# Two-layer encoder with gated linear attention, spatial gating and convolutional feed-forward

A Trainium2 kernel in raw Bass, and a series of changes to it. Each change is traced through the code, then its result is given.

The kernel runs `DEPTH` = 2 layers over activations held in SBUF, with weights streamed by the sync engine into four slab buffers. The scalar and gpsimd engines split each slab into a high and a low part, and the tensor engine multiplies the pairs with three matmuls per product into four `acc` PSUM banks. Smaller results such as token sums, gates, cumulative decays, states and scores pass through four `side` banks, assigned by a name's index in `SIDE` modulo 4. Many intermediate tensors share `arena`, cut into slots of 512 columns that several names reuse at different times. Ordering comes from explicit semaphores, most of whose expected values grow with the layer index `L`.

## The inputs

The reference program's inputs, by name, type and shape:

~~~text
x: float32 [1, 512, 1024]
g_mix: float32 [2, 1024]
w_in: float32 [2, 1024, 2592]
w_s: float32 [2, 4, 128, 128]
b_s: float32 [2, 4, 128]
ln_g: float32 [2, 4, 128]
ln_b: float32 [2, 4, 128]
w_gate_f: float32 [2, 16, 256]
b_gate_f: float32 [2, 256]
w_gate_b: float32 [2, 16, 256]
b_gate_b: float32 [2, 256]
g_gla: float32 [2, 4, 128]
w_out: float32 [2, 1024, 1024]
g_ffn: float32 [2, 1024]
w_up: float32 [2, 1024, 5632]
conv_w: float32 [2, 3, 5632]
conv_b: float32 [2, 5632]
w_down: float32 [2, 2816, 1024]
g_final: float32 [1024]
~~~

## The kernel

This version passes the check below. Parts that the changes do not touch are left out, as marked.

~~~python
from contextlib import ExitStack
import concourse.bass as bass
from concourse import mybir
F32 = mybir.dt.float32
F32R = mybir.dt.float32r
U32 = mybir.dt.uint32
ALU = mybir.AluOpType
ACT = mybir.ActivationFunctionType
P = 128
D, S, DEPTH = 1024, 512, 2
KT = D // P
CH = S // P
HEADS, DK = 4, 64
RANK = 16
DFF = 2816
FT = DFF // P
FULL_PARTS = 2
LAST_TILES = FT - FULL_PARTS * KT
EPS = 1e-6
RING = 4
SLAB = KT * P
N_K, N_Q, N_VB, N_VA, N_U, N_G, N_OUT = 0, 2, 4, 8, 12, 16, 20
N_FFN = N_OUT + KT
PART = 3 * KT
N_LAST = N_FFN + FULL_PARTS * PART
NS = N_LAST + 2 * LAST_TILES + KT
assert NS % RING == 0 and N_FFN % RING == 0 and N_LAST % RING == 0 and LAST_TILES % 2 == 0
SIDE = (["sum", "rankT", "spread"] + [f"z{t}" for t in range(4)] + [f"cum{t}" for t in range(4)]
        + [f"tail{c}" for c in range(4)] + ["keys0", "keys1"] + [f"state{s}" for s in range(3)]
        + [f"score_{d}{h}" for h in range(4) for d in "fb"] + [f"o{h}" for h in range(4)]
        + ["mix0", "mix1", "osum", "mix2", "mix3"] + [f"ospread{h}" for h in range(4)]
        + ["ffn_sum", "ffn_spread"])
NSIDE = len(SIDE)
def encoder(nc, xT, slabs, rank_w, gate_w, spatial_w, spatial_b, ln_gb, gains, gla_gain, conv, consts, outT):
    with ExitStack() as ctx:
        def sb(name, shape, dt=F32):
            return ctx.enter_context(nc.sbuf_tensor(name, shape, dt))
        def sem(name):
            return ctx.enter_context(nc.semaphore(name))
# ... lines 40 to 44 left out
        with nc.sbuf_tensor("u", [P, 4 * S], F32) as u:
            pass
        feat2_hi = sb("feat2_hi", [P, 4 * S], F32R)
        with nc.sbuf_tensor("va", [P, 4 * S], F32) as va:
# ... lines 49 to 58 left out
        RW = KT * 2 * RANK
# ... lines 60 to 67 left out
        consts_sb = sb("consts_sb", [P, 5 * P])
        ones_r = sb("ones_r", [P, P], F32R)
        ones = ones_r[:, :].bitcast(F32)
        eps = sb("eps", [P, 1])
        std = sb("std", [P, CH])
        rstd = sb("rstd", [P, CH])
        decay = sb("decay", [P, 4 * CH])
        bn = sb("bn", [P, 16 * 6])
        mv = sb("mv", [P, 16 * 2])
        ln_std = sb("ln_std", [P, 16])
        ln_rstd = sb("ln_rstd", [P, 16])
        o_std = sb("o_std", [P, 16])
        o_rstd = sb("o_rstd", [P, 16])
        o_rstd_parts = sb("o_rstd_parts", [P, 2 * 16], F32R)
        ident, upto, since, after, before = (consts_sb[:, i * P:(i + 1) * P] for i in range(5))
        def slot(i, n=1):
            return arena[:, i * S:(i + n) * S]
        kT, qT = [slot(0), slot(1)], [slot(2), slot(3)]
        A = [slot(h) for h in range(4)]
        la = [slot(4 + t) for t in range(4)]
        kend = la
        osq = la
        softplus = [slot(12 + t) for t in range(4)]
        qd = [slot(8 + t) for t in range(4)]
        diag = slot(11)
        odiag = [[part[:, h * S:(h + 1) * S] for h in range(4)] for part in (feat2_hi, feat2_lo)]
        ki = [slot(12 + t) for t in range(4)]
# ... lines 95 to 99 left out
        YW = S + 2
# ... lines 101 to 103 left out
        acc = [ctx.enter_context(nc.psum_tensor(f"acc{i}", [P, S], F32)) for i in range(RING)]
        side_banks = [ctx.enter_context(nc.psum_tensor(f"side{i}", [P, S], F32)) for i in range(RING)]
        side_at = {name: i for i, name in enumerate(SIDE)}
        def side(name):
            return side_banks[side_at[name] % RING]
        def featT(hi, k):
            if k < 4:
                return (feat_hi if hi else feat_lo)[:, k * S:(k + 1) * S]
            return (feat2_hi if hi else feat2_lo)[:, (k - 4) * S:(k - 3) * S]
        def rank_part(lo):
            return rank_split[:, 0:2 * RW].rearrange("p (k two r) -> p k two r", k=KT, two=2)[:, :, lo, :]
        def rank_of(L):
            return rank_raw[:, bass.ds(L * RW, RW)].rearrange("p (k r) -> p k r", k=KT)
        def xg_out(m):
            return slot(12 + m)
        x_loaded = [sem(f"x_loaded{i}") for i in range(4)]
        gains_loaded, par_loaded = sem("gains_loaded"), sem("par_loaded")
        rank_loaded, vec_loaded = sem("rank_loaded"), sem("vec_loaded")
        raw_loaded = [sem(f"raw_loaded{i}") for i in range(RING)]
        hi_done, lo_done = sem("hi_done"), sem("lo_done")
        group_used = sem("group_used")
        acc_ready = sem("acc_ready")
        side_ready = sem("side_ready")
        ones_set, setup_done = sem("ones_set"), sem("setup_done")
        rank_hi_done, rank_lo_done = sem("rank_hi_done"), sem("rank_lo_done")
        xg_hi_done, xg_ready = sem("xg_hi_done"), sem("xg_ready")
        sq_done, ssq_added = sem("sq_done"), sem("ssq_added")
        std_done, rstd_done = sem("std_done"), sem("rstd_done")
        diag_done, rstdT_done = sem("diag_done"), sem("rstdT_done")
        kT_done, qT_done = sem("kT_done"), sem("qT_done")
        rankT_done = sem("rankT_done")
        softplus_done, la_done = sem("softplus_done"), sem("la_done")
        cum_exp_done = sem("cum_exp_done")
        qk_done = sem("qk_done")
        vb_done = sem("vb_done")
        tail_done, kend_done = sem("tail_done"), sem("kend_done")
        state_done = sem("state_done")
        va_gelu = sem("va_gelu")
        bn_done, mv_done = sem("bn_done"), sem("mv_done")
        ln_std_done, ln_rstd_done = sem("ln_std_done"), sem("ln_rstd_done")
        vhat_done, vn_done = sem("vhat_done"), sem("vn_done")
        u_lin, u_gelu = sem("u_lin"), sem("u_gelu")
# ... lines 146 to 158 left out
        NF = KT + FT
        NX = 4 * KT
        NY = 2 * FT
        def on_its_own(eng):
            eng.sem_inc(waits_passed, 1)
        block = ctx.enter_context(nc.Block())
        @block.sync
        def _(sp):
            def load_slab(L, q, j):
                sp.wait_ge(lo_done, L * NS + q * RING + (j + 1))
                sp.dma_start(w_raw[:, j * SLAB:(j + 1) * SLAB],
                             slabs[bass.ds(L * NS + q * RING + j, 1), :, :].rearrange("o p n -> (o p) n")
                             ).then_inc(raw_loaded[j], 16)
            with sp.Fori(0, DEPTH) as L:
                for j in range(RING):
                    load_slab(L, 0, j)
                with sp.If(L < 1):
                    sp.dma_start(rank_raw[:, :], rank_w).then_inc(rank_loaded, 16)
                    sp.dma_start(consts_sb[:, :], consts).then_inc(vec_loaded, 16)
                    sp.dma_start(gla_sb[:, :], gla_gain).then_inc(vec_loaded, 16)
                    sp.dma_start(conv_sb[:, :], conv).then_inc(vec_loaded, 16)
                for dst, src in (
                        (gate_sb[:, :], gate_w[bass.ds(L, 1), :, :].rearrange("o p n -> (o p) n")),
                        (spatial_sb[:, :], spatial_w[bass.ds(L, 1), :, :].rearrange("o p n -> (o p) n")),
                        (spatial_b_sb[:, :], spatial_b[bass.ds(L, 1), :].broadcast_to([P, HEADS * P])),
                        (ln_sb[:, :], ln_gb[bass.ds(L, 1), :].broadcast_to([P, 2 * HEADS * P]))):
                    sp.dma_start(dst, src).then_inc(par_loaded, 16)
                with sp.Fori(1, NS // RING) as q:
                    for j in range(RING):
                        load_slab(L, q, j)
            for m in range(KT):
                sp.wait_ge(final_done, m + 1)
                sp.dma_start(outT[m * P:(m + 1) * P, :], xg_out(m)).then_inc(out_stored, 16)
            sp.wait_ge(out_stored, 16 * KT)
        @block.gpsimd
        def _(pool):
            pool.memset(ones, 1.0).then_inc(ones_set, 1)
            pool.memset(rank_split[:, 2 * RW:2 * RW + P - 4 * RANK].bitcast(F32), 0.0).then_inc(setup_done, 1)
            pool.memset(eps[:, :], EPS).then_inc(lo_done, RING)
            with pool.Fori(0, DEPTH * NS // RING) as q:
                for j in range(RING):
                    w = slice(j * SLAB, (j + 1) * SLAB)
                    pool.wait_ge(hi_done, q * RING + (j + 1))
                    pool.tensor_tensor(w_lo[:, w], w_raw[:, w], w_hi[:, w].bitcast(F32),
                                       ALU.subtract).then_inc(lo_done, 1)
        @block.scalar
        def _(act):
            def split_hi(n, j):
                w = slice(j * SLAB, (j + 1) * SLAB)
                act.activation(w_hi[:, w], w_raw[:, w], ACT.Copy).then_inc(hi_done, 1)
            def split_after(L, n):
                j = n % RING if isinstance(n, int) else None
                split_next(L, n, j)
            def split_next(L, n, j):
                act.wait_ge(raw_loaded[j], 16 * (L * (NS // RING)) + 16 * (n // RING + 2))
                split_hi(n, j)
            def gain_hi(m, r):
                act.activation(xg_hi[:, bass.ds(m * S, S)], x[:, bass.ds(m * S, S)], ACT.Copy,
                               scale=gains_sb[:, bass.ds(r * KT + m, 1)]).then_inc(xg_hi_done, 1)
            def square(m, r, buffer):
                act.activation(sq[buffer], x[:, bass.ds(m * S, S)], ACT.Square).then_inc(sq_done, 1)
            def emit(m, j, r, x_count, square_first):
                act.wait_ge(*x_count)
                on_its_own(act)
                for step in ("square", "gain") if square_first else ("gain", "square"):
                    if step == "gain":
                        gain_hi(m, r)
                    else:
                        act.wait_ge(ssq_added, r * (KT + 1) + m)
                        on_its_own(act)
                        square(m, r, j % 2)
            def root(L, name, done, count, r_ap, scale, n):
                act.wait_ge(side_ready, count)
                act.activation(r_ap, side(name)[:, 0:n], ACT.Sqrt, bias=eps[:, 0:1], scale=scale).then_inc(done, 1)
            act.dma_start(gains_sb[:, :], gains).then_inc(gains_loaded, 16)
            for c in range(4):
                rows = xT[c * 2 * P:(c + 1) * 2 * P, :].rearrange("(k p) s -> p k s", p=P)
                act.dma_start(x[:, c * 2 * S:(c + 1) * 2 * S].rearrange("p (k s) -> p k s", k=2),
                              rows).then_inc(x_loaded[c], 16)
            act.wait_ge(ones_set, 1)
            act.activation(std[:, 0:1], ones[:, 0:1], ACT.Copy)
            act.wait_ge(gains_loaded, 16)
            for c in range(4):
                act.wait_ge(x_loaded[c], 16)
                gain_hi(2 * c, 0)
                gain_hi(2 * c + 1, 0)
# ... lines 245 to 249 left out
            with act.Fori(0, DEPTH) as L:
                def acc_at(n):
                    act.wait_ge(acc_ready, L * NS + n)
                def side_wait(name):
                    act.wait_ge(side_ready, L * NSIDE + (side_at[name] + 1))
                act.wait_ge(rank_loaded, 16)
                act.activation(rank_part(0), rank_of(L), ACT.Copy).then_inc(rank_hi_done, 1)
                acc_at(1)
                split_after(L, 0)
                acc_at(2)
                split_after(L, 1)
                root(L, "sum", std_done, L * NSIDE + 1, std[:, :], 1.0 / D, CH)
                side_wait("spread")
                act.activation(rstdT[:, :], side("spread")[:, :], ACT.Copy).then_inc(rstdT_done, 1)
                acc_at(3)
                split_after(L, 2)
                for t in range(CH):
                    side_wait(f"z{t}")
                    act.activation(softplus[t], side(f"z{t}")[:, :], ACT.Abs).then_inc(softplus_done, 1)
                    act.wait_ge(softplus_done, L * 12 + (2 * t + 1))
                    act.activation(softplus[t], softplus[t], ACT.Exp, scale=-1.0).then_inc(softplus_done, 1)
                acc_at(4)
                split_after(L, 3)
                for t in range(CH):
                    act.wait_ge(softplus_done, L * 12 + (2 * t + 2))
                    act.activation(softplus[t], softplus[t], ACT.Ln, bias=ones[:, 0:1]).then_inc(softplus_done, 1)
                act.wait_ge(group_used, L * 6 + 1)
                split_after(L, 4)
                act.wait_ge(group_used, L * 6 + 2)
                split_after(L, 5)
                for t in range(4):
                    side_wait(f"cum{t}")
                    cum = side(f"cum{t}")
                    act.wait_ge(la_done, L * 4 + 4)
                    act.activation(qd[t], cum[:, :], ACT.Exp, scale=1.0 / 16).then_inc(cum_exp_done, 1)
                    act.activation(ki[t], cum[:, :], ACT.Exp, scale=-1.0 / 16).then_inc(cum_exp_done, 1)
                    edge = P - 1 if t < 2 else 0
                    act.activation(decay[:, t * CH:(t + 1) * CH],
                                   cum[:, :].rearrange("p (c i) -> p c i", c=CH)[:, :, edge],
                                   ACT.Exp, scale=1.0 / 16).then_inc(cum_exp_done, 1)
                act.wait_ge(group_used, L * 6 + 3)
                split_after(L, 6)
                for t in range(CH):
                    acc_at(N_VB + t + 1)
                    if t == CH - 1:
                        split_after(L, 7)
                    act.activation(vb[t], acc[t][:, :], ACT.Copy, scale=rstd[:, t:t + 1]).then_inc(vb_done, 1)
                for c in range(CH):
                    side_wait(f"tail{c}")
                    act.activation(kend[c], side(f"tail{c}")[:, :], ACT.Exp, scale=1.0 / 16).then_inc(tail_done, 1)
                act.wait_ge(group_used, L * 6 + 4)
                split_after(L, 8)
                act.wait_ge(group_used, L * 6 + 5)
                split_after(L, 9)
                act.wait_ge(group_used, L * 6 + 6)
                split_after(L, 10)
                for t in range(CH):
# ... lines 307 to 309 left out
                    act.activation(va[:, t * S:(t + 1) * S], acc[t][:, :], ACT.Gelu,
                                   scale=rstd[:, t:t + 1]).then_inc(va_gelu, 1)
                def copy_score(h):
                    side_wait(f"score_f{h}")
                    act.activation(A[h], side(f"score_f{h}")[:, :], ACT.Copy).then_inc(score_copied, 1)
                def gelu_u(h):
                    act.wait_ge(u_lin, L * 4 + (h + 1))
                    uh = u[:, h * S:(h + 1) * S]
                    act.activation(uh, uh, ACT.Gelu).then_inc(u_gelu, 1)
                def square_o(h):
                    side_wait(f"o{h}")
                    act.activation(osq[h], side(f"o{h}")[:, :], ACT.Square).then_inc(osq_done, 1)
                acc_at(N_U + 1)
# ... lines 323 to 325 left out
                act.activation(ln_std[:, :], mv[:, :].rearrange("p (a b) -> p a b", b=2)[:, :, 1], ACT.Sqrt,
                               bias=eps[:, 0:1]).then_inc(ln_std_done, 1)
                gelu_u(0)
                acc_at(N_U + 2)
# ... lines 330 to 344 left out
                def hi_of(count, src, k):
                    act.wait_ge(*count)
                    act.activation(featT(True, k), src, ACT.Copy).then_inc(feat_hi_done, 1)
                def silu_g(h):
                    act.wait_ge(g_lin, L * 4 + (h + 1))
                    act.activation(g[h], g[h], ACT.Silu).then_inc(g_silu, 1)
# ... lines 351 to 425 left out
        def _(dve):
            def gain_lo(m, r):
                w = bass.ds(m * S, S)
                dve.wait_ge(xg_hi_done, r * KT + m + 1)
                dve.scalar_tensor_tensor(out=xg_lo[:, w], in0=x[:, w], scalar=gains_sb[:, bass.ds(r * KT + m, 1)],
                                         in1=xg_hi[:, w].bitcast(F32), op0=ALU.mult,
                                         op1=ALU.subtract).then_inc(xg_ready, 1)
            def add_square(m, r, buffer):
                dve.wait_ge(sq_done, r * KT + m + 1)
                dve.wait_ge(ssq_added, r * (KT + 1) + m + 1)
                dve.tensor_tensor(ssq[:, :], ssq[:, :], sq[buffer], ALU.add).then_inc(ssq_added, 1)
            def token_scale(r):
                dve.wait_ge(std_done, r + 1)
                dve.reciprocal(rstd[:, :], std[:, :]).then_inc(rstd_done, 1)
                dve.wait_ge(rstd_done, r + 1)
                dve.tensor_tensor(diag.rearrange("p (c i) -> p c i", c=CH),
                                  ident.unsqueeze(1).broadcast_to([P, CH, P]),
                                  rstd[:, :].unsqueeze(2).broadcast_to([P, CH, P]), ALU.mult).then_inc(diag_done, 1)
                dve.memset(ssq[:, :], 0.0).then_inc(ssq_added, 1)
            dve.memset(ssq[:, :], 0.0).then_inc(ssq_added, 1)
            dve.memset(rankT[4 * RANK:4 * RANK + 1, :], 1.0).then_inc(setup_done, 1)
            dve.sem_inc(x_done, RING)
            dve.wait_ge(gains_loaded, 16)
            for half in (range(0, KT // 2), range(KT // 2, KT)):
                for m in half:
                    gain_lo(m, 0)
                for m in half:
                    add_square(m, 0, m)
            with dve.Fori(0, DEPTH) as L:
                def acc_at(n):
                    dve.wait_ge(acc_ready, L * NS + n)
                def side_wait(name):
                    dve.wait_ge(side_ready, L * NSIDE + (side_at[name] + 1))
                dve.wait_ge(rank_hi_done, L + 1)
                dve.tensor_tensor(rank_part(1), rank_of(L), rank_part(0).bitcast(F32),
                                  ALU.subtract).then_inc(rank_lo_done, 1)
                dve.wait_ge(vec_loaded, 3 * 16)
                token_scale(L * 2)
                dve.wait_ge(rstdT_done, L * 2 + 1)
                side_wait("rankT")
                dve.tensor_tensor(rankT[0:4 * RANK, :], side("rankT")[0:4 * RANK, :], rstdT[0:4 * RANK, :],
                                  ALU.mult).then_inc(rankT_done, 1)
                for t in range(2):
                    acc_at(N_K + t + 1)
                    dve.tensor_tensor(kT[t], acc[t][:, :], rstdT[:, :], ALU.mult).then_inc(kT_done, 1)
                for t in range(2):
                    acc_at(N_Q + t + 1)
                    dve.scalar_tensor_tensor(out=qT[t], in0=acc[2 + t][:, :], scalar=DK ** -0.5, in1=rstdT[:, :],
                                             op0=ALU.mult, op1=ALU.mult).then_inc(qT_done, 1)
                for t in range(CH):
                    dve.wait_ge(softplus_done, L * 12 + (8 + t + 1))
                    dve.scalar_tensor_tensor(out=la[t], in0=side(f"z{t}")[:, :], scalar=0.0, in1=softplus[t],
                                             op0=ALU.min, op1=ALU.subtract).then_inc(la_done, 1)
                dve.wait_ge(qT_done, L * 2 + 2)
                for t in range(4):
                    dve.wait_ge(cum_exp_done, L * 12 + (3 * t + 2))
                    dve.tensor_tensor(qd[t], qd[t], qT[t % 2], ALU.mult).then_inc(qk_done, 1)
                    dve.tensor_tensor(ki[t], ki[t], kT[t % 2], ALU.mult).then_inc(qk_done, 1)
                for c in range(CH):
                    side_wait(f"keys{c // 2}")
                    dve.wait_ge(tail_done, L * 4 + (c + 1))
                    ke = kend[c].rearrange("p (d n) -> p d n", d=2)
                    keys = side(f"keys{c // 2}")[:, (c % 2) * 256:(c % 2 + 1) * 256]
                    dve.tensor_tensor(ke, ke, keys.unsqueeze(1).broadcast_to([P, 2, 256]),
                                      ALU.mult).then_inc(kend_done, 1)
                side_wait("state0")
                dve.wait_ge(cum_exp_done, L * 12 + 12)
                dve.tensor_copy(state[:, 0, :, :, :].rearrange("p d r e -> p (d r e)"),
                                side("state0")[:, :]).then_inc(state_done, 1)
                for s in range(1, 3):
                    side_wait(f"state{s}")
                    dve.wait_ge(state_done, L * 9 + (1 + 4 * (s - 1)))
                    for dr in range(4):
                        chunk = s if dr < 2 else CH - 1 - s
                        dve.scalar_tensor_tensor(out=state[:, s, dr // 2, dr % 2, :],
                                                 in0=state[:, s - 1, dr // 2, dr % 2, :],
                                                 scalar=decay[:, dr * CH + chunk:dr * CH + chunk + 1],
                                                 in1=side(f"state{s}")[:, dr * P:(dr + 1) * P],
                                                 op0=ALU.mult, op1=ALU.add).then_inc(state_done, 1)
                for t in range(CH):
                    dve.wait_ge(va_gelu, L * 4 + (t + 1))
# ... lines 507 to 514 left out
                def scale_u(h):
                    acc_at(N_U + h + 1)
                    dve.tensor_tensor(u[:, h * S:(h + 1) * S], acc[h][:, :], rstdT[:, :], ALU.mult).then_inc(u_lin, 1)
                def select_scores(h):
                    side_wait(f"score_b{h}")
                    dve.wait_ge(score_copied, L * 4 + (h + 1))
                    on_its_own(dve)
                    dve.copy_predicated(A[h].rearrange("p (c i) -> p c i", c=CH),
                                        after.bitcast(U32).unsqueeze(1).broadcast_to([P, CH, P]),
                                        side(f"score_b{h}")[:, :].rearrange("p (c i) -> p c i", c=CH)
                                        ).then_inc(score_done, 1)
                def layernorm(t):
                    for h in range(HEADS):
                        i = t * HEADS + h
                        vi = va[:, i * P:(i + 1) * P]
                        dve.tensor_scalar(vi, vi, mv[:, i * 2:i * 2 + 1], ln_rstd[:, i:i + 1],
                                          ALU.subtract, ALU.mult).then_inc(vhat_done, 1)
                    vt = va[:, t * S:(t + 1) * S]
                    dve.wait_ge(vhat_done, L * 16 + 4 * (t + 1))
                    dve.tensor_tensor(vt, vt, ln_sb[:, 0:S], ALU.mult).then_inc(vn_done, 1)
                    dve.wait_ge(vn_done, L * 8 + (2 * t + 1))
                    dve.tensor_tensor(vt, vt, ln_sb[:, S:2 * S], ALU.add).then_inc(vn_done, 1)
                def gain_o(h):
                    dve.wait_ge(osq_done, L * 4 + (h + 1))
                    dve.tensor_scalar(A[h], side(f"o{h}")[:, :], gla_sb[:, bass.ds(L * HEADS + h, 1)], None,
                                      ALU.mult).then_inc(og_done, 1)
# ... lines 541 to 559 left out
                def scale_g(h):
                    acc_at(N_G + h + 1)
                    dve.tensor_tensor(g[h], acc[h][:, :], rstdT[:, :], ALU.mult).then_inc(g_lin, 1)
                def mix(h):
                    side_wait(f"mix{h}")
                    dve.tensor_tensor(mt[h].rearrange("p (c i) -> p c i", c=CH),
                                      side(f"mix{h}")[:, :].rearrange("p (c i) -> p c i", c=CH),
                                      spatial_b_sb[:, h * P:(h + 1) * P].unsqueeze(1).broadcast_to([P, CH, P]),
                                      ALU.add).then_inc(mixed, 1)
                    dve.wait_ge(mixed, L * 4 + (h + 1))
                    dve.wait_ge(u_gelu, L * 4 + (h + 1))
                    dve.tensor_tensor(mt[h], mt[h], u[:, h * S:(h + 1) * S], ALU.mult).then_inc(u_mixed, 1)
                def lo_of(src, k):
                    dve.wait_ge(feat_hi_done, L * NF + (k + 1))
                    dve.tensor_tensor(featT(False, k), src, featT(True, k).bitcast(F32),
                                      ALU.subtract).then_inc(feat_ready, 1)
                def diagonal_o(h):
                    for part in range(2):
                        a = part * 16 + h * CH
                        dve.tensor_tensor(odiag[part][h].rearrange("p (c i) -> p c i", c=CH),
                                          ident.unsqueeze(1).broadcast_to([P, CH, P]),
                                          o_rstd_parts[:, a:a + CH].bitcast(F32).unsqueeze(2)
                                          .broadcast_to([P, CH, P]), ALU.mult).then_inc(odiag_done, 1)
                def norm_o(h):
                    side_wait(f"ospread{h}")
                    dve.wait_ge(og_done, L * 4 + (h + 1))
                    dve.tensor_tensor(mt[h], A[h], side(f"ospread{h}")[:, :], ALU.mult).then_inc(o_normed, 1)
                    dve.wait_ge(o_normed, L * 4 + (h + 1))
                    dve.wait_ge(g_silu, L * 4 + (h + 1))
                    dve.tensor_tensor(mt[h], mt[h], g[h], ALU.mult).then_inc(o_gated, 1)
# ... lines 590 to 622 left out
                def add_to_x(n, m, j, count):
                    dve.wait_ge(acc_ready, n + 1)
                    dve.tensor_tensor(x[:, bass.ds(m * S, S)], x[:, bass.ds(m * S, S)], acc[j][:, :],
                                      ALU.add).then_inc(x_done, 1)
# ... lines 627 to 639 left out
                def up_quad(slab, tile, feat, feat_lo_of):
                    def low_part(b):
                        dve.wait_ge(feat_hi_done, L * NF + tile + (b + KT + 1))
                        dve.tensor_tensor(feat_lo_of(b), gated[b], feat(b).bitcast(F32),
                                          ALU.subtract).then_inc(feat_ready, 1)
                    for b in range(2):
                        f = L * FT + tile + b
                        for v in range(2):
# ... lines 648 to 650 left out
                            dve.tensor_tensor(y[j][:, 1:S + 1], acc[j][:, :], rstdT[:, :],
                                              ALU.mult).then_inc(y_ready, 1)
                            if b == 1 and v == 0:
                                low_part(0)
                            dve.wait_ge(centre_done, f * 2 + v + 1)
                            for tap in (0, 2):
                                dve.scalar_tensor_tensor(out=z[j], in0=y[j][:, tap:tap + S],
                                                         scalar=conv_sb[:, bass.ds(coef + tap, 1)], in1=z[j],
                                                         op0=ALU.mult, op1=ALU.add).then_inc(taps_done, 1)
                                dve.wait_ge(taps_done, f * 4 + (2 * v + tap // 2 + 1))
                        dve.wait_ge(silu_done, f + 1)
                        dve.tensor_tensor(gated[b], z[2 * b], z[2 * b + 1], ALU.mult).then_inc(gated_done, 1)
                    low_part(1)
                with dve.Fori(0, FULL_PARTS) as part:
# ... lines 665 to 674 left out
                            lambda b: featT(False, 2 * q + b))
                with dve.Fori(0, KT // RING) as q:
                    for j in range(RING):
                        m = q * RING + j
                        add_to_x(L * NS + m + (N_LAST + 2 * LAST_TILES), m, j, None)
                        add_square(m, L * 2 + 2, j % 2)
                        gain_lo(m, L * 2 + 2)
            token_scale(2 * DEPTH)
            dve.wait_ge(side_ready, DEPTH * NSIDE + 2)
            for m in range(KT):
                col = 2 * DEPTH * KT + m
                dve.scalar_tensor_tensor(out=xg_out(m), in0=x[:, m * S:(m + 1) * S],
                                         scalar=gains_sb[:, col:col + 1], in1=side("spread")[:, :],
                                         op0=ALU.mult, op1=ALU.mult).then_inc(final_done, 1)
        @block.tensor
        def _(pe):
            def three(out, w_pair, a_pair, first, last):
                (wh, wl), (ah, al) = w_pair, a_pair
                pe.matmul(out, wh, ah, start=first, stop=False)
                pe.matmul(out, wh, al, start=False, stop=False)
                return pe.matmul(out, wl, ah, start=False, stop=last)
            def w_block(j, at, n=P):
                a = j * SLAB + at
                return w_hi[:, a:a + n], w_lo[:, a:a + n]
            def xg(k, a=0, n=S):
                return xg_hi[:, k * S + a:k * S + a + n], xg_lo[:, k * S + a:k * S + a + n]
            def feat(k):
                return featT(True, k), featT(False, k)
            def project(j, source, blocks=KT, ready=None):
                for k in range(blocks):
                    if ready is not None:
                        pe.wait_ge(ready[0], ready[1] + (k + 1))
                    last = three(acc[j][:, :], w_block(j, k * P), source(k), k == 0, k == blocks - 1)
                last.then_inc(acc_ready, 1)
            def project_pair(source, blocks, ready):
                for k, j in [(k, j) for j in range(2) for k in range(blocks - 1)] + [(blocks - 1, 0), (blocks - 1, 1)]:
                    if j == 0:
                        pe.wait_ge(ready[0], ready[1] + (k + 1))
                    last = three(acc[j][:, :], w_block(j, k * P), source(k), k == 0, k == blocks - 1)
                    if k == blocks - 1:
                        last.then_inc(acc_ready, 1)
            def token_sums(name, r):
                pe.wait_ge(ssq_added, (r + 1) * (KT + 1))
                for c in range(CH):
                    last = pe.matmul(side(name)[:, c:c + 1], ssq[:, c * P:(c + 1) * P], ones[:, 0:1],
                                     start=True, stop=True)
                last.then_inc(side_ready, 1)
            def spread(name, d):
                pe.matmul(side(name)[:, :], ones[:, :], d, start=True, stop=True).then_inc(side_ready, 1)
            pe.wait_ge(ones_set, 1)
            pe.wait_ge(setup_done, 2)
            with pe.Fori(0, DEPTH) as L:
                def slab_wait(n):
                    pe.wait_ge(lo_done, L * NS + (n + 1 + RING))
                for tiles in ((0, 1, 2, 3), (4, 5), (6,), (7,)):
                    for j in range(2):
                        if tiles[0] == 0:
# ... lines 732 to 739 left out
                    for j in range(2):
# ... lines 741 to 745 left out
                        if tiles[-1] == KT - 1:
                            last.then_inc(acc_ready, 1)
                pe.wait_ge(rank_lo_done, L + 1)
                for k in range(KT):
                    if k == 3:
                        token_sums("sum", L * 2)
                    for part in range(2):
                        last = pe.matmul(side("rankT")[:, :], rank_split[:, k * 4 * RANK:k * 4 * RANK + P],
                                         xg(k)[part], start=(k == 0 and part == 0), stop=(k == KT - 1 and part == 1))
                last.then_inc(side_ready, 1)
                pe.wait_ge(diag_done, L * 2 + 1)
                spread("spread", diag)
# ... lines 758 to 761 left out
                for t in range(CH):
                    pe.matmul(side(f"z{t}")[:, :], rankT[:, t * P:(t + 1) * P], gate_sb[:, :],
                              start=True, stop=True).then_inc(side_ready, 1)
                slab_wait(3)
                project(3, xg)
                def token_major(n0, s, bank_free):
                    slab_wait(n0 + s)
                    for kk in range(2):
                        k = 2 * s + kk
                        for t in range(CH):
                            if k == 0:
                                pe.wait_ge(*bank_free(t))
                            (wh, wl), (ah, al) = w_block(s, kk * S, S), xg(k, t * P, P)
                            pe.matmul(acc[t][:, :], ah, wh, start=(k == 0), stop=False)
                            pe.matmul(acc[t][:, :], al, wh, start=False, stop=False)
                            last = pe.matmul(acc[t][:, :], ah, wl, start=False, stop=(k == KT - 1))
                            if k == KT - 1:
                                last.then_inc(acc_ready, 1)
                    if s < 3:
                        last.then_inc(group_used, 1)
                def vb_bank(t):
                    return (kT_done, L * 2 + (t + 1)) if t < 2 else (qT_done, L * 2 + (t - 1))
                token_major(N_VB, 0, vb_bank)
                token_major(N_VB, 1, vb_bank)
                for dt in range(4):
                    pe.wait_ge(la_done, L * 4 + 4)
                    for c in range(CH):
                        last = pe.matmul(side(f"cum{dt}")[:, c * P:(c + 1) * P], la[c][:, dt * P:(dt + 1) * P],
                                         upto if dt < 2 else since, start=True, stop=True)
                    last.then_inc(side_ready, 1)
                token_major(N_VB, 2, None)
                token_major(N_VB, 3, None)
                for c in range(CH):
                    pe.wait_ge(cum_exp_done, L * 12 + 3 * (c + 1))
                    pe.matmul(side(f"tail{c}")[:, 0:256], after, la[c][:, 0:256], start=True, stop=True)
                    pe.matmul(side(f"tail{c}")[:, 256:512], before, la[c][:, 256:512],
                              start=True, stop=True).then_inc(side_ready, 1)
                for i in range(2):
                    pe.wait_ge(tail_done, L * 4 + (i + 1))
                    for c in (2 * i, 2 * i + 1):
                        for t in range(2):
                            last = pe.transpose(side(f"keys{i}")[:, (c % 2) * 256 + t * P:(c % 2) * 256 + (t + 1) * P],
                                                kT[t][:, c * P:(c + 1) * P], ident)
                    last.then_inc(side_ready, 1)
                token_major(N_VA, 0, lambda t: (vb_done, L * 4 + (t + 1)))
                token_major(N_VA, 1, None)
                for s in range(3):
                    if s < 2:
                        pe.wait_ge(tail_done, L * 4 + (s + 3))
                    pe.wait_ge(kend_done, L * 4 + 4)
                    for d, c in ((0, s), (1, CH - 1 - s)):
                        for h in range(HEADS):
                            a = (h % 2) * DK
                            last = pe.matmul(side(f"state{s}")[a:a + DK, (2 * d + h // 2) * P:(2 * d + h // 2 + 1) * P],
                                             kend[c][:, d * 256 + h * DK:d * 256 + (h + 1) * DK],
                                             vb[c][:, h * P:(h + 1) * P], start=True, stop=True)
                    last.then_inc(side_ready, 1)
                token_major(N_VA, 2, None)
                token_major(N_VA, 3, None)
                def scores(h):
                    a, pair = (h % 2) * DK, h // 2
                    for d, name in ((0, f"score_f{h}"), (1, f"score_b{h}")):
                        pe.wait_ge(*score_bank[name])
                        for c in range(CH):
                            w = slice(c * P, (c + 1) * P)
                            last = pe.matmul(side(name)[:, w], ki[2 * d + pair][a:a + DK, w],
                                             qd[2 * d + pair][a:a + DK, w], start=True, stop=True)
                        last.then_inc(side_ready, 1)
                score_bank = {
                    "score_f0": (kend_done, L * 4 + 4), "score_b0": (state_done, L * 9 + 1),
# ... lines 832 to 850 left out
                def mix(h):
                    for c in range(CH):
                        last = pe.matmul(side(f"mix{h}")[:, c * P:(c + 1) * P], va[:, (c * 4 + h) * P:(c * 4 + h + 1) * P],
                                         spatial_sb[:, h * P:(h + 1) * P], start=True, stop=True)
                    last.then_inc(side_ready, 1)
# ... lines 856 to 872 left out
                for h in range(HEADS):
# ... lines 874 to 882 left out
                    elif h == 1:
                        pe.wait_ge(osq_done, L * 4 + 4)
                        pe.wait_ge(og_done, L * 4 + 3)
                        for i in range(16):
                            last = pe.matmul(side("osum")[:, i:i + 1], osq[i // 4][:, (i % 4) * P:(i % 4 + 1) * P],
                                             ones[:, 0:1], start=True, stop=True)
                        last.then_inc(side_ready, 1)
                        pe.wait_ge(og_done, L * 4 + 4)
                        mix(2)
                        pe.wait_ge(mixed, L * 4 + 1)
                        mix(3)
                    else:
                        for i in (0, 1) if h == 2 else (2, 3):
                            pe.wait_ge(odiag_done, L * 8 + 2 * (i + 1))
                            pe.wait_ge(*((mixed, L * 4 + 2), (o_std_done, L + 1),
                                         (mixed, L * 4 + 3), (mixed, L * 4 + 4))[i])
                            for part in range(2):
                                last = pe.matmul(side(f"ospread{i}")[:, :], ones_r[:, :], odiag[part][i],
                                                 start=(part == 0), stop=(part == 1))
                            last.then_inc(side_ready, 1)
                with pe.Fori(0, KT // RING) as q:
                    for j in (1, 2, 3):
                        pe.wait_ge(lo_done, L * NS + q * RING + (N_OUT + j + 1 + RING))
                        pe.wait_ge(g_lin, L * 4 + (j + 1))
# ... lines 907 to 923 left out
                def up_rest(slab, y_before, quads):
                    with pe.Fori(1, quads) as q:
                        for j in range(RING):
                            pe.wait_ge(lo_done, L * NS + q * RING + (slab + j + 1 + RING))
                            pe.wait_ge(y_ready, L * NY + q * RING + (y_before + j + 1 - RING))
                            project(j, xg)
                def down(slab, x_before, y_before, blocks, feats):
                    with pe.Fori(0, KT // RING) as q:
                        for j in (1, 2, 3):
                            pe.wait_ge(lo_done, L * NS + q * RING + (slab + j + 1 + RING))
                            pe.wait_ge(y_ready, L * NY + (y_before + j + 1))
                            pe.wait_ge(x_done, L * NX + q * (j + 1) + (x_before + RING))
                            if j == 1:
                                project_pair(feat, blocks, (feat_ready, L * NF + feats))
                            else:
                                project(j, feat, blocks)
# ... lines 940 to 949 left out
def kernel(x, g_mix, w_in, w_s, b_s, ln_g, ln_b, w_gate_f, b_gate_f, w_gate_b, b_gate_b,
# ... lines 951 to 959 left out
    def channel_major(w, rows, col):
        t = len(rows) // P
        out = np.zeros((P, SLAB), f32)
        out[:, :t * P] = w[rows.start:rows.stop, col:col + P].reshape(t, P, P).transpose(1, 0, 2).reshape(P, t * P)
        return out
    def token_major(w, s, col):
        return w[2 * s * P:2 * (s + 1) * P, col:col + S].reshape(2, P, S).transpose(1, 0, 2).reshape(P, SLAB)
    A_W = B_W = 512
    QK = HEADS * DK
    U, VA, Q, K, VB, G = 0, A_W, 2 * A_W, 2 * A_W + QK, 2 * A_W + 2 * QK, 2 * A_W + 2 * QK + B_W
    R = G + B_W
# ... lines 971 to 1010 left out
    args = [nc.dram_tensor(n, a.shape, F32, kind="ExternalInput").ap() for n, a in arrays.items()]
    args.append(nc.dram_tensor("outT", (D, S), F32, kind="ExternalOutput").ap())
# ... lines 1013 to 1016 left out
~~~

## The check

Each version is built for the chip and then run in the instruction-level simulator with its race detector on. The run must end, and the outputs must be finite and agree with the reference within bounds. A version can fail by a data race (a PSUM bank conflict among them), a semaphore race, a deadlock, NaN or inf, wrong values, a read of memory that it has not written, or a refusal by the build. The simulator fills memory that was never written with NaN and refuses most reads of bytes that still belong to an earlier tile.

## Change 1, to the kernel above

~~~diff
--- before.py
+++ after.py
@@ -71,6 +71,7 @@
         eps = sb("eps", [P, 1])
         std = sb("std", [P, CH])
         rstd = sb("rstd", [P, CH])
+        total = sb("total", [P, 4 * CH])
         decay = sb("decay", [P, 4 * CH])
         bn = sb("bn", [P, 16 * 6])
         mv = sb("mv", [P, 16 * 2])
@@ -85,7 +86,8 @@
         kT, qT = [slot(0), slot(1)], [slot(2), slot(3)]
         A = [slot(h) for h in range(4)]
         la = [slot(4 + t) for t in range(4)]
-        kend = la
+        keT = la
+        kend = [slot(c) for c in range(4)]
         osq = la
         softplus = [slot(12 + t) for t in range(4)]
         qd = [slot(8 + t) for t in range(4)]
~~~

The change moves `kend` from the `la` slots 4–7 to slots 0–3, adds the alias `keT` for `la`, and allocates a buffer `total`. Two things are to be checked: whether the vector engine's `qd` and `ki` products have read `qT` and `kT` before the `tail` Exp writes `kend`, and whether the transposes into `keys0` and `keys1` read `kT` while slots 0–1 still hold it.

`kT, qT = [slot(0), slot(1)], [slot(2), slot(3)]`, so `kend[0]` and `kend[1]` now cover `kT`, and the other two cover `qT`. The scalar engine writes `kend[c]` behind `side_wait(f"tail{c}")`. The tensor engine raises that count after `pe.wait_ge(cum_exp_done, L * 12 + 3 * (c + 1))`, which is a scalar-engine count. The last vector-engine count waited for on this path is `la_done` at `L * 4 + 4`, from before the products.

The vector engine multiplies `ki[2]` by `kT[t % 2]`, slot 0, once `cum_exp_done` has reached 8, and then raises `qk_done`. No step between the cumulative sums and the `tail` Exp waits for `qk_done`. The Exp into `kend[0]` can therefore write slot 0 before `ki[2]` has read `kT[0]`, which is a data race.

The transposes read `kT[t]` after `pe.wait_ge(tail_done, L * 4 + (i + 1))`. With `tail_done` at 1, slot 0 already holds an exponential, so `keys0` would be built from it. This second fault comes later, because that wait needs the racing write to have finished.

Verdict: it fails with a data race.

Result: the version failed with a data race.

~~~text
RaceCondition: Single-core race (core 0)
WRITE(arena) without proper synchronization with prior op READ(arena) which is DVE instruction #37, but this WRITE is only synchronized with DVE instructions through #31.
Prior Instruction I-1800 : DVE TensorTensor out=[dt.float32@arena_set+7168:[[11776, 128], [1, 512]]] in=[dt.float32@arena_set+7168:[[11776, 128], [1, 512]], dt.float32@arena_set:[[11776, 128], [1, 512]]] op=AluOpType.mult  update:S[qk_done]++1
Current Instruction I-422 : ACT Activation wait:S[side_ready]>=R[Activation_tmp_419] out=[dt.float32@arena_set:[[11776, 128], [1, 512]]] in=[dt.float32@side3_set:[[512, 128], [1, 512]], 0, 0.0625, 0] func=ActivationFunctionType.Exp  update:S[tail_done]++1
~~~

## Change 2, to the kernel above

~~~diff
--- before.py
+++ after.py
@@ -124,7 +124,7 @@
         group_used = sem("group_used")
         acc_ready = sem("acc_ready")
         side_ready = sem("side_ready")
-        ones_set, setup_done = sem("ones_set"), sem("setup_done")
+        setup_done = sem("setup_done")
         rank_hi_done, rank_lo_done = sem("rank_hi_done"), sem("rank_lo_done")
         xg_hi_done, xg_ready = sem("xg_hi_done"), sem("xg_ready")
         sq_done, ssq_added = sem("sq_done"), sem("ssq_added")
@@ -192,7 +192,7 @@
             sp.wait_ge(out_stored, 16 * KT)
         @block.gpsimd
         def _(pool):
-            pool.memset(ones, 1.0).then_inc(ones_set, 1)
+            pool.memset(ones, 1.0).then_inc(setup_done, 1)
             pool.memset(rank_split[:, 2 * RW:2 * RW + P - 4 * RANK].bitcast(F32), 0.0).then_inc(setup_done, 1)
             pool.memset(eps[:, :], EPS).then_inc(lo_done, RING)
             with pool.Fori(0, DEPTH * NS // RING) as q:
@@ -235,7 +235,7 @@
                 rows = xT[c * 2 * P:(c + 1) * 2 * P, :].rearrange("(k p) s -> p k s", p=P)
                 act.dma_start(x[:, c * 2 * S:(c + 1) * 2 * S].rearrange("p (k s) -> p k s", k=2),
                               rows).then_inc(x_loaded[c], 16)
-            act.wait_ge(ones_set, 1)
+            act.wait_ge(setup_done, 1)
             act.activation(std[:, 0:1], ones[:, 0:1], ACT.Copy)
             act.wait_ge(gains_loaded, 16)
             for c in range(4):
@@ -721,8 +721,7 @@
                 last.then_inc(side_ready, 1)
             def spread(name, d):
                 pe.matmul(side(name)[:, :], ones[:, :], d, start=True, stop=True).then_inc(side_ready, 1)
-            pe.wait_ge(ones_set, 1)
-            pe.wait_ge(setup_done, 2)
+            pe.wait_ge(setup_done, 3)
             with pe.Fori(0, DEPTH) as L:
                 def slab_wait(n):
                     pe.wait_ge(lo_done, L * NS + (n + 1 + RING))
~~~

The change removes `ones_set`, lets `setup_done` count the `ones` memset with the `rank_split` and `rankT` memsets, and makes the scalar engine wait for 1 and the tensor engine for 3. Two things are to be checked: whether `setup_done` at 3 covers all three memsets for the tensor engine, and whether `setup_done` at 1 guarantees that `ones` is written before the scalar engine reads it.

`setup_done` receives three increments of 1: the `ones` and `rank_split` memsets on gpsimd and the `rankT` memset on the vector engine. The tensor engine's `pe.wait_ge(setup_done, 3)` needs their full sum. The value 3 exists only when all three memsets are complete, so this wait covers them whatever their order.

The scalar engine waits with `act.wait_ge(setup_done, 1)` and then reads `ones[:, 0:1]`. The vector engine reaches `dve.memset(rankT[4 * RANK:4 * RANK + 1, :], 1.0).then_inc(setup_done, 1)` after only the `ssq` memset, with no wait on gpsimd. The two engines run independently, so either the `ones` memset or the `rankT` memset can bring the count to 1 first. If `rankT` comes first, the wait passes while `ones` is unwritten. One count with two possible sources identifies neither, which is a semaphore race.

The copied value goes to `std[:, 0:1]`, which `root` rewrites before `token_scale` reads `std` past `std_done`. On a chip that early copy would not reach the output, but the check refuses a wait that does not name its producer.

Verdict: it fails with a semaphore race.

Result: the version failed with a semaphore race.

~~~text
SemaphoreRace: Activation (I-219) waits for semaphore $117 setup_done >= 1, which can be met by Pool (I-183) (incremented it to 1) and also by DVE (I-1672) (incremented it to 3): on hardware the wait may pass after either.
~~~

## Change 3, to the kernel above

~~~diff
--- before.py
+++ after.py
@@ -707,7 +707,9 @@
                     last = three(acc[j][:, :], w_block(j, k * P), source(k), k == 0, k == blocks - 1)
                 last.then_inc(acc_ready, 1)
             def project_pair(source, blocks, ready):
-                for k, j in [(k, j) for j in range(2) for k in range(blocks - 1)] + [(blocks - 1, 0), (blocks - 1, 1)]:
+                early = blocks - 2
+                for k, j in ([(k, j) for j in range(2) for k in range(early)]
+                             + [(k, j) for k in range(early, blocks) for j in range(2)]):
                     if j == 0:
                         pe.wait_ge(ready[0], ready[1] + (k + 1))
                     last = three(acc[j][:, :], w_block(j, k * P), source(k), k == 0, k == blocks - 1)
@@ -719,9 +721,14 @@
                     last = pe.matmul(side(name)[:, c:c + 1], ssq[:, c * P:(c + 1) * P], ones[:, 0:1],
                                      start=True, stop=True)
                 last.then_inc(side_ready, 1)
+            def keep_busy(products):
+                for _ in range(products):
+                    pe.matmul(side_banks[3][:, 0:P], ones, ones, start=True, stop=True)
             def spread(name, d):
                 pe.matmul(side(name)[:, :], ones[:, :], d, start=True, stop=True).then_inc(side_ready, 1)
             pe.wait_ge(ones_set, 1)
+            with pe.Fori(0, 6):
+                keep_busy(4)
             pe.wait_ge(setup_done, 2)
             with pe.Fori(0, DEPTH) as L:
                 def slab_wait(n):
~~~

The change interleaves the last two blocks of `project_pair` between its two banks, and adds 24 `keep_busy` matmuls into `side_banks[3]` before the layer loop. Two things are to be checked: whether every product in `project_pair` follows its `feat_ready` wait and enters its `acc` bank once between start and stop, and whether `z0`, the first result in `side_banks[3]`, is independent of what `keep_busy` leaves.

For `blocks` = 8, `early` is 6. The first list gives k = 0 to 5 for bank 0 and then for bank 1; the second gives (6, 0), (6, 1), (7, 0), (7, 1). That is 16 pairs, each once, and any `blocks` of 2 or more, `LAST_TILES` = 6 included, divides in the same way. Every (k, 0) waits for `ready[1] + (k + 1)`, and every (k, 1) is issued after its (k, 0). k = 0 comes first and k = `blocks - 1` last in each bank, so start and stop fall once. `acc[0]` and `acc[1]` are 2 KiB each, and by the Trainium skill's page "PSUM — Partial Sum Buffer" a starting matmul clears bits only in its own bank. `acc_ready` still rises for bank 0 and then bank 1.

`z0` has index 3 in `SIDE`, hence `side_banks[3]`. The 24 `keep_busy` products read `ones` after `ones_set` and increment nothing, so `side_wait("z0")` still means count 4, after `sum`, `rankT` and `spread`. Matmuls complete in program order, per the skill's page "TensorE: Matmul & The Clock Gate". The `z0` matmul then writes all 512 columns on 128 partitions with `start=True`, overwriting every leftover.

Verdict: it passes the check.

Result: the version passed the check.
